# A change to a kernel

A Trainium2 kernel in Tile. Each change is traced through the code before it is run; then its result is given, and at the end why.

## The reference

~~~python
import math
import jax
import jax.numpy as jnp
from jax import lax
import numpy as np
D_MODEL = 1024
BATCH = 1
SEQ = 1024
DEPTH = 1
DEC_BATCH = 1
DEC_SEQ = 256
PAST_LEN = 128
D_CONV = D_MODEL
CONV_WIDTH = 3
D_MLSTM = D_MODEL
N_MLSTM_HEADS = 4
HEAD_DIM = D_MLSTM // N_MLSTM_HEADS
CHUNK = 128
N_GATE_SLOTS = 4
D_IN = 4 * D_CONV + 5 * D_MLSTM + N_GATE_SLOTS * N_MLSTM_HEADS + 2 * D_MODEL
EPS = 1e-6
NEG_BIG = -1e30
kernel_name = "hybrid_conv_mlstm_bidir_encoder"
def rms_norm(x, g):
    xf = x.astype(jnp.float32)
    y = xf * lax.rsqrt(jnp.mean(xf * xf, axis=-1, keepdims=True) + EPS)
    return (y * g.astype(jnp.float32)).astype(x.dtype)
def split_combined(p):
    sizes = [D_CONV, D_CONV, D_CONV, D_CONV,
             D_MLSTM, D_MLSTM, D_MLSTM, D_MLSTM, D_MLSTM,
             N_GATE_SLOTS * N_MLSTM_HEADS,
             2 * D_MODEL]
    idx = []
    acc = 0
    for s in sizes[:-1]:
        acc += s
        idx.append(acc)
    return jnp.split(p, idx, axis=-1)
def centred_dwconv3(u, w, b):
    up = jnp.pad(u, ((0, 0), (1, 1), (0, 0)))
    return up[:, :-2] * w[0] + up[:, 1:-1] * w[1] + up[:, 2:] * w[2] + b
def mlstm_chunkwise(q, k, v, i_pre, f_pre):
    bsz, seq, nh, d = q.shape
    nc = seq // CHUNK
    def chunks4(a):
        return a.reshape(bsz, nc, CHUNK, nh, d).transpose(1, 0, 3, 2, 4)
    def chunks3(a):
        return a.reshape(bsz, nc, CHUNK, nh).transpose(1, 0, 3, 2)
    logf = jax.nn.log_sigmoid(f_pre)
    mask = jnp.tril(jnp.ones((CHUNK, CHUNK), dtype=bool))
    def body(carry, inp):
        C, n, m = carry
        qc, kc, vc, ic, lfc = inp
        b = jnp.cumsum(lfc, axis=-1)
        Dlog = b[..., :, None] - b[..., None, :] + ic[..., None, :]
        Dlog = jnp.where(mask, Dlog, NEG_BIG)
        inter = b + m[..., None]
        m_t = jnp.maximum(jnp.max(Dlog, axis=-1), inter)
        Dexp = jnp.exp(Dlog - m_t[..., None])
        inter_w = jnp.exp(inter - m_t)
        S = jnp.einsum('bhtd,bhsd->bhts', qc, kc) * Dexp
        num = jnp.einsum('bhts,bhsd->bhtd', S, vc) + inter_w[..., None] * jnp.einsum('bhtd,bhde->bhte', qc, C)
        den_raw = jnp.sum(S, axis=-1) + inter_w * jnp.einsum('bhtd,bhd->bht', qc, n)
        den = jnp.maximum(jnp.abs(den_raw), jnp.exp(-m_t))
        h = num / den[..., None]
        bL = b[..., -1]
        a = bL[..., None] - b + ic
        m_new = jnp.maximum(bL + m, jnp.max(a, axis=-1))
        w = jnp.exp(a - m_new[..., None])
        decay = jnp.exp(bL + m - m_new)
        C_new = decay[..., None, None] * C + jnp.einsum('bhs,bhsd,bhse->bhde', w, kc, vc)
        n_new = decay[..., None] * n + jnp.einsum('bhs,bhsd->bhd', w, kc)
        return (C_new, n_new, m_new), h
    init = (jnp.zeros((bsz, nh, d, d), jnp.float32),
            jnp.zeros((bsz, nh, d), jnp.float32),
            jnp.zeros((bsz, nh), jnp.float32))
    _, hs = lax.scan(body, init, (chunks4(q), chunks4(k), chunks4(v), chunks3(i_pre), chunks3(logf)))
    return hs.transpose(1, 0, 3, 2, 4).reshape(bsz, seq, nh, d)
def mixer_layer(x, c, w_ada, b_ada, norm_g, w_in, b_gates, conv_w, conv_b, mh_norm_g,
                w_proj_conv, w_proj_mlstm, w_out):
    bsz, seq, _ = x.shape
    mod = c @ w_ada + b_ada
    shift, scale, gate = jnp.split(mod[:, None, :], 3, axis=-1)
    h = rms_norm(x, norm_g) * (1.0 + scale) + shift
    p = h @ w_in
    cb, cc, cx, cz, q, k, v, o, mz, gpre, gmerge = split_combined(p)
    y_conv = cb * centred_dwconv3(cc * cx, conv_w, conv_b) * jax.nn.silu(cz)
    qf = q.astype(jnp.float32).reshape(bsz, seq, N_MLSTM_HEADS, HEAD_DIM)
    kf = k.astype(jnp.float32).reshape(bsz, seq, N_MLSTM_HEADS, HEAD_DIM) * (HEAD_DIM ** -0.5)
    vf = v.astype(jnp.float32).reshape(bsz, seq, N_MLSTM_HEADS, HEAD_DIM)
    g = gpre.astype(jnp.float32).reshape(bsz, seq, N_GATE_SLOTS, N_MLSTM_HEADS) + b_gates.astype(jnp.float32)
    h_fwd = mlstm_chunkwise(qf, kf, vf, g[:, :, 0], g[:, :, 1])
    h_bwd = jnp.flip(mlstm_chunkwise(jnp.flip(qf, 1), jnp.flip(kf, 1), jnp.flip(vf, 1),
                                     jnp.flip(g[:, :, 2], 1), jnp.flip(g[:, :, 3], 1)), 1)
    hm = h_fwd + h_bwd
    hm = hm * lax.rsqrt(jnp.mean(hm * hm, axis=-1, keepdims=True) + EPS)
    hm = hm * mh_norm_g.astype(jnp.float32).reshape(N_MLSTM_HEADS, HEAD_DIM)
    hm = hm.reshape(bsz, seq, D_MLSTM).astype(x.dtype)
    y_m = jax.nn.sigmoid(o) * hm * jax.nn.silu(mz)
    g_conv, g_mlstm = jnp.split(jax.nn.sigmoid(gmerge), 2, axis=-1)
    merged = g_conv * (y_conv @ w_proj_conv) + g_mlstm * (y_m @ w_proj_mlstm)
    return x + gate * (merged @ w_out)
def setup_inputs(seed: int = 0) -> dict:
    key = jax.random.key(seed)
    ks = jax.random.split(key, 20)
    f32 = jnp.float32
    D = D_MODEL
    nrm = lambda k, shape, s: jax.random.normal(k, shape, f32) * s
    forget_base = 3.0 + jnp.linspace(0.0, 3.0, N_MLSTM_HEADS, dtype=f32)
    b_gates = jnp.stack([
        nrm(ks[0], (DEPTH, N_MLSTM_HEADS), 0.1),
        forget_base + nrm(ks[1], (DEPTH, N_MLSTM_HEADS), 0.1),
        nrm(ks[2], (DEPTH, N_MLSTM_HEADS), 0.1),
        forget_base + nrm(ks[3], (DEPTH, N_MLSTM_HEADS), 0.1),
    ], axis=1)
    return {
        "x_prompt": nrm(ks[4], (BATCH, SEQ, D), 1.0),
        "x_sample": nrm(ks[5], (DEC_BATCH, DEC_SEQ, D), 1.0),
        "c_prompt": nrm(ks[6], (BATCH, D), 1.0),
        "c_sample": nrm(ks[7], (DEC_BATCH, D), 1.0),
        "w_ada": nrm(ks[8], (DEPTH, D, 3 * D), 0.1 * D ** -0.5),
        "b_ada": nrm(ks[9], (DEPTH, 3 * D), 0.02),
        "norm_g": 1.0 + nrm(ks[10], (DEPTH, D), 0.02),
        "w_in": nrm(ks[11], (DEPTH, D, D_IN), D ** -0.5),
        "b_gates": b_gates,
        "conv_w": nrm(ks[12], (DEPTH, CONV_WIDTH, D_CONV), CONV_WIDTH ** -0.5),
        "conv_b": nrm(ks[13], (DEPTH, D_CONV), 0.02),
        "mh_norm_g": 1.0 + nrm(ks[14], (DEPTH, D_MLSTM), 0.02),
        "w_proj_conv": nrm(ks[15], (DEPTH, D_CONV, D), D_CONV ** -0.5),
        "w_proj_mlstm": nrm(ks[16], (DEPTH, D_MLSTM, D), D_MLSTM ** -0.5),
        "w_out": nrm(ks[17], (DEPTH, D, D), D ** -0.5),
        "final_norm_g": 1.0 + nrm(ks[18], (D,), 0.02),
    }
def reference(x_prompt, x_sample, c_prompt, c_sample, w_ada, b_ada, norm_g, w_in, b_gates,
              conv_w, conv_b, mh_norm_g, w_proj_conv, w_proj_mlstm, w_out, final_norm_g):
    def trunk(x, c):
        for l in range(DEPTH):
            x = mixer_layer(x, c, w_ada[l], b_ada[l], norm_g[l], w_in[l], b_gates[l], conv_w[l],
                            conv_b[l], mh_norm_g[l], w_proj_conv[l], w_proj_mlstm[l], w_out[l])
        return rms_norm(x, final_norm_g)
    y_prompt = trunk(x_prompt, c_prompt)
    y_sample = trunk(x_sample, c_sample)
    return (y_prompt, y_sample)
_drawn_inputs = setup_inputs
def setup_inputs(seed=0):
    import zlib
    import numpy as np
    out = dict(_drawn_inputs(seed))
    spreads = {}
    factors = {'b_ada': 6.929,
     'norm_g': 8.0,
     'b_gates': 4.101,
     'conv_b': 172.109,
     'mh_norm_g': 200.0,
     'w_proj_mlstm': 3.117,
     'final_norm_g': 22.149}
    for name, (base, spread) in spreads.items():
        noise = np.random.default_rng([zlib.crc32(name.encode()), seed]).standard_normal(out[name].shape)
        drawn = base * np.exp(spread * noise) if base else spread * noise
        out[name] = jnp.asarray(drawn.astype(out[name].dtype))
    for name, factor in factors.items():
        out[name] = (out[name] * factor).astype(out[name].dtype)
    return out
~~~

## The kernel

This version passes the check below. Parts that the changes do not touch are left out, as marked.

~~~python
from contextlib import ExitStack
from itertools import chain
import concourse.bass as bass
import concourse.tile as tile
from concourse import mybir
from concourse.masks import make_identity
from concourse._compat import with_exitstack
F32 = mybir.dt.float32
F32R = mybir.dt.float32r
AF = mybir.ActivationFunctionType
ALU = mybir.AluOpType
DRAM = bass.MemoryType.DRAM
PSUM = bass.MemoryType.PSUM
P = 128
D = 1024
KT = D // P
# ... lines 17 to 20 left out
NC = T // P
EPS = 1e-6
# ... lines 23 to 31 left out
def fp(ap):
    return ap.bitcast(F32)
class Board:
    HANDOFF, EACH, ISSUE, LAND, KB_US = .2, .04, .4, 2.2, 230.0
    SOON, AHEAD, FIRST = .25, 1.5, 0.0
# ... lines 37 to 43 stand in the diff
            if self.t is None:
                self.t = self.pool.tile(self.shape, self.dt, tag=self.tag, bufs=self.bufs, name=self.tag)
    class Op:
        pass
    def __init__(self):
        self.ops, self.step = [], 0
        self.writer, self.readers, self.places = {}, {}, {}
    def buf(self, pool, shape, dt, tag, bufs, t=None):
        b = self.Buf(pool, shape, dt, tag, bufs, t)
        self.places.setdefault((id(pool), tag), []).append(b)
        return b
    def op(self, eng, us, f, r=(), w=(), after=(), low=False, slack=0.0):
        o = self.Op()
        o.eng, o.us, o.f, o.low, o.step, o.n, o.played, o.slack = eng, us, f, low, self.step, len(self.ops), False, slack
        o.before = set(after)
# ... lines 59 to 71 left out
        o.bufs = list(dict.fromkeys(b for t in (*r, *w) for b in (t if isinstance(t, tuple) else (t,)) if isinstance(b, self.Buf)))
# ... lines 73 to 76 left out
    def order(self):
        free = dict.fromkeys(("PE", "DVE", "ACT", "POOL", "SP"), 0.0)
        lanes = free["SP"] = self.FIRST
        after, count = {}, {}
        for o in self.ops:
            o.before = {b for b in o.before if not b.played}
            count[o] = len(o.before)
            for b in sorted(o.before, key=lambda b: b.n):
                after.setdefault(b, []).append(o)
# ... lines 86 to 92 stand in the diff
        ready = [o for o in self.ops if not count[o]]
        at, res = {}, []
        def begin(o):
            t = free[o.eng]
            if o.low and o.eng == "SP":
                t = max(t, lanes - self.AHEAD)
            for b in o.before:
                t = max(t, b.end + (0.0 if b.eng == o.eng and b.eng != "SP" else self.HANDOFF + o.slack))
# ... lines 101 to 106 stand in the diff
            return t
        while ready:
            first = None
            can = []
            for o in ready:
                t = begin(o)
                if t is not None:
# ... lines 114 to 121 left out
            if eng == "SP":
# ... lines 123 to 126 left out
                o.end = free[eng] = t + o.us + self.EACH
            for b in o.bufs:
# ... lines 129 to 135 stand in the diff
                    spare[id(b.pool), b.tag].append(max(u.end for u in b.users if not u.played))
            res.append(o)
# ... lines 138 to 150 left out
        for key in list(self.places):
# ... lines 152 to 161 left out
):
    nc = tc.nc
    V, A, G, PE = nc.vector, nc.scalar, nc.gpsimd, nc.tensor
    dma = nc.sync.dma_start
# ... lines 166 to 174 left out
    const = ctx.enter_context(tc.tile_pool(name="const", bufs=1))
    dram = ctx.enter_context(tc.tile_pool(name="dram", bufs=1, space=DRAM))
# ... lines 177 to 181 left out
    yc_dr = [dram.tile([D, T], F32, name="yc_dr" + part) for part in "HL"]
    kn_dr = dram.tile([T, D], F32, name="kn_dr")
    ex_dr = dram.tile([NH * NC // 2, P, 4 * P], F32, name="ex_dr")
    ym_dr = dram.tile([D, T], F32, name="ym_dr")
    og_dr = dram.tile([D, T], F32, name="og_dr")
    th_dr = dram.tile([2 * D, T], F32, name="th_dr")
    qT_dr = dram.tile([D, T], F32, name="qT_dr")
# ... lines 189 to 195 stand in the diff
    G.memset(masks[:], 0.0)
    G.affine_select(out=masks[:, 0, :], in_=masks[:, 0, :], pattern=[[-1, P]], compare_op=ALU.is_ge,
                    fill=NEG, base=0, channel_multiplier=1)
    G.affine_select(out=masks[:, 1, :], in_=masks[:, 1, :], pattern=[[1, P]], compare_op=ALU.is_ge,
# ... lines 200 to 218 left out
    def load_pair(pool, src, ca, cb, bufs):
        raws = []
        for j in range(2):
            raw = pool.tile([P, 4, 2 * P], F32, tag="raw", bufs=bufs, name="raw")
# ... lines 223 to 229 left out
    def split_w(pool, src, eng, shape=(P, 4, P)):
        wh = pool.tile(list(shape), F32R, tag="wh", name="wh")
        wl = pool.tile(list(shape), F32R, tag="wl", name="wl")
# ... lines 233 to 235 left out
    s1 = const.tile([P, KT, 2], F32, name="s1")
    shf = const.tile([P, KT, 2], F32, name="shf")
    board = Board()
    op, buf = board.op, board.buf
    hand = ctx.enter_context(ExitStack())
    hand.enter_context(tc.manual_schedule(engines={e.engine for e in (V, A, G, PE, nc.sync)}))
    wp = ctx.enter_context(tc.tile_pool(name="wp", bufs=4))
    xstack = ctx.enter_context(ExitStack())
    cp = xstack.enter_context(tc.tile_pool(name="cp", bufs=5))
    xp = xstack.enter_context(tc.tile_pool(name="xp", bufs=17))
# ... lines 246 to 255 left out
    def load(kb, dst, src, r, w, low=False):
        op("SP", kb, lambda: dma(dst(), src), r=r, w=w, low=low)
    def store(kb, dst, src, r, w=()):
# ... lines 259 to 262 left out
        wh, wl = (buf(wp, list(shape), F32R, nm, 4) for nm in ("wh", "wl"))
        op("ACT", .63, lambda: A.copy(wh[:], src()), r=r, w=[wh])
        op("POOL", 1.4, lambda: G.tensor_tensor(out=wl[:], in0=src(), in1=fp(wh[:]), op=ALU.subtract), r=[*r, wh], w=[wl])
# ... lines 266 to 276 left out
        bs = []
# ... lines 278 to 287 left out
        bs = [[buf(xp, [P, TH2], F32R, "xt", 17) for _ in range(4)] for _ in range(2)]
# ... lines 289 to 295 left out
    rst, ssq = (const.tile([P, NC], F32, name=nm) for nm in ("rst", "ssq"))
    GROUPS = [range(0, 3), range(3, 5), range(5, 8), range(8, 10)]
    def both_parts(nm, src, ks=range(4)):
# ... lines 299 to 303 left out
            op("DVE", .83, lambda hi=hi, lo=lo, x=x: V.tensor_tensor(out=lo(), in0=x[:], in1=fp(hi()), op=ALU.subtract),
               r=[(x, 0), (x, 1), bh], w=[bl])
    def combine(out, a, b, o=ALU.subtract):
        for i in range(4):
            op("DVE", .83, lambda i=i: V.tensor_tensor(out=out[i][:], in0=a[i][:], in1=b[i][:], op=o),
               r=[(a[i], 0), (a[i], 1), (b[i], 0), (b[i], 1)], w=[(out[i], 0), (out[i], 1)])
# ... lines 310 to 328 left out
                    op("DVE", 1.3, lambda c=c, x=x, out=out: V.tensor_tensor_reduce(
                        out=out(), in0=x(), in1=x(), op0=ALU.mult,
                        op1=ALU.add, scale=1.0, scalar=0.0, accum_out=ssq[:, c:c + 1]), r=[tok], w=[jt, ("ssq", c)])
# ... lines 332 to 335 left out
            op("DVE", .2, lambda: V.tensor_scalar(out=ssq[:, s], in0=ssq[:, s], scalar1=1.0 / D, scalar2=EPS, op0=ALU.mult,
                                                  op1=ALU.add), r=sq, w=sq)
# ... lines 338 to 348 left out
                op("DVE", .75, lambda c=c, x=x: V.tensor_scalar(out=x(), in0=x(), scalar1=rst[:, c:c + 1], scalar2=None,
                                                                op0=ALU.mult), r=[tok, ("rst", cs[0])], w=[tok])
# ... lines 351 to 365 left out
                    op("DVE", .39 + .1 * len(cs), lambda px=px, dst=dst, d0=d0, sc=sc, sh=sh: V.tensor_scalar(
                        out=dst[:, d0:d0 + tn], in0=px[:, :tn], scalar1=sc, scalar2=sh, op0=ALU.mult, op1=ALU.add),
                       r=[px, tok], w=[(dst, int(d0 > 0))])
# ... lines 369 to 373 left out
        op("DVE", .15, lambda: V.tensor_copy(cz4()[:, :, 0:2], cv_), r=[ctok], w=[ctok])
# ... lines 375 to 398 left out
        half = (lambda i: ident[:, 64 * i:64 * i + 64].rearrange("p (j r) -> p j r", r=32)[:, :, 0:2])
        op("DVE", .15, lambda: V.tensor_tensor(out=sel[:], in0=half(0), in1=half(1), op=ALU.add), w=["sel"])
# ... lines 401 to 423 left out
            op("DVE", .65, lambda: V.tensor_copy(m[:].rearrange("p a b -> p (a b)"), t[:, hf, :]), r=[(t, hf)], w=[m])
# ... lines 425 to 429 left out
        def fetch(*items):
            for it in items:
                board.step = -20
                if it[0] == "x":
                    for c in GROUPS[it[1]]:
                        load_x(c)
                    board.step = -14 if it[1] < 2 else -5
                    norm_x(GROUPS[it[1]])
                elif it[0] == "r":
                    later_rows(True)
                elif it[0] == "w":
                    load_wa(it[1])
                    board.step = -18 + it[1] // 4 * 16
                    if it[1] < 7:
                        adaln(it[1])
                else:
                    early_load(*it)
        fetch(("w", 0), ("x", 0), ("w", 1), ("w", 2), ("r",), ("x", 1), ("w", 3), (0, 8))
        B11, B21, B12, B22 = (xt[jl] for jl in ((0, 0), (1, 0), (0, 1), (1, 1)))
        lows, highs = range(4), range(4, 8)
        for kt in lows:
# ... lines 451 to 460 left out
        for kt in lows:
# ... lines 462 to 466 left out
        for kt in lows:
# ... lines 468 to 500 left out
        at[0] = 12
    def qtile():
        return buf(rp, [P, TH2], F32, "q", 5)
    def big():
        return buf(rp, [P, T], F32, "big", 2)
# ... lines 506 to 510 left out
        A.activation(out, in_, AF.Tanh, bias=zero[:, 0:1], scale=0.5)
    def times_1p(out, th, x):
        V.scalar_tensor_tensor(out=out, in0=th, scalar=1.0, in1=x, op0=ALU.add, op1=ALU.mult)
# ... lines 514 to 535 left out
        def load(self):
            ca, cb = self.cols
            self.raw = [raw_tile() for _ in range(2)]
            for j, raw in enumerate(self.raw):
                if cb == ca + P:
                    load(512, lambda raw=raw: raw[:], win[:, 4 * j:4 * j + 4, ca:ca + 2 * P], (), [(raw, 0), (raw, 1)])
                else:
                    for i, c in enumerate((ca, cb)):
                        load(256, lambda raw=raw, i=i: raw[:, :, i * P:(i + 1) * P], win[:, 4 * j:4 * j + 4, c:c + P],
                             (), [(raw, i)])
# ... lines 546 to 550 left out
        def comb(self, x, y, o=ALU.subtract):
            t = buf(cp, [P, 4, P], F32, "comb", 5)
            op("DVE", .9, lambda: V.tensor_tensor(out=t[:], in0=x(), in1=y(), op=o), r=[x.tok, y.tok], w=[t])
            f = (lambda: t[:])
            f.tok = t
            return f
# ... lines 557 to 583 left out
        def plus(acc, t, dst=None):
            dst = dst or new_q()
            op("DVE", .82, lambda: V.tensor_tensor(out=two(dst()), in0=acc[:, :, 0:TQ], in1=two(t()), op=ALU.add),
               r=[acc, t.tok], w=[dst.tok])
            return dst
        def out(self, i, acc, t, spent=False):
            dst, then = self.o[i]
            if dst is not None:
                dst = dst()
            then(self.plus(acc, t, t if spent and dst is None else dst))
# ... lines 594 to 634 left out
    todo, made, at, lasts = [], {}, [0], []
    def add(st, jobs=None):
        todo.extend((st, i) for i in (range(len(st.jobs)) if jobs is None else jobs))
# ... lines 638 to 642 left out
        st, i = todo[k]
# ... lines 644 to 646 left out
        _, mv, take = st.jobs[i]
        acc = buf(psX, [P, 2, 512], F32, "acc", 3)
# ... lines 649 to 660 left out
    def advance(until):
        for k in range(at[0], until):
            go(k)
        at[0] = until
# ... lines 665 to 703 left out
            op("POOL", 1.65, lambda: G.tensor_tensor(out=dst(), in0=dst(), in1=t(), op=ALU.mult), r=[dst.tok, t.tok], w=[dst.tok])
# ... lines 705 to 738 left out
                    op("POOL", 1.6, lambda: G.tensor_tensor(out=cv().bitcast(F32R), in0=cv(), in1=H(), op=ALU.subtract),
                       r=[cv.tok, H.tok], w=[cv.tok])
# ... lines 741 to 768 left out
        places = [big() for _ in range(2)]
# ... lines 770 to 775 left out
        def parts():
            V.tensor_copy(gw()[:, :, 0:16], graw())
            V.tensor_tensor(out=gw()[:, :, 16:32], in0=graw(), in1=fp(gw()[:, :, 0:16]), op=ALU.subtract)
# ... lines 779 to 794 left out
        gb = Slice(a, lo_)
# ... lines 796 to 801 left out
            op("DVE", .82, lambda ps=ps, g=g: V.tensor_tensor(out=two(g()[0:32, :]), in0=head(ps), in1=two(gb()[0:32, :]), op=ALU.add),
               r=[ps, gb.tok], w=[g.tok])
# ... lines 804 to 817 left out
        places = [big(), big()]
# ... lines 819 to 856 left out
        then("DVE", .25)(lambda: V.scalar_tensor_tensor(out=e[:], in0=f, scalar=-1.0, in1=f, op0=ALU.mult, op1=ALU.min))
# ... lines 858 to 952 left out
        then("DVE", .2)(lambda: V.tensor_scalar(out=kind(3), in0=kind(3), scalar1=KSC, scalar2=None, op0=ALU.mult))
# ... lines 954 to 956 left out
        acc = (lambda: place[:, 0:2 * P].rearrange("p (s n) -> p s n", s=2))
        tok = (place, 0)
# ... lines 959 to 975 left out
            op("DVE", .3, lambda: V.tensor_scalar(out=acc()[0:1].rearrange("p s n -> p (s n)"), in0=total[0:1, 0:2 * P],
                                                  scalar1=0.5, scalar2=None, op0=ALU.mult), r=[total], w=[tok])
# ... lines 978 to 980 left out
    def weights(i):
# ... lines 982 to 987 left out
        for d in range(2):
            for j in range(2):
                op("ACT", .39, lambda d=d, j=j: A.activation(abc()[:, d, j, :], abc()[:, d, j, :], AF.Exp,
                                                             bias=gx[:, d, 2 * i + j:2 * i + j + 1], scale=1.0),
# ... lines 992 to 1002 left out
    ends = [len(todo)]
    for n in range(KT):
        add(og_pair(n))
        ends.append(len(todo))
    for j in range(KT):
        for st in conv_pairs(j):
            add(st)
# ... lines 1010 to 1016 stand in the diff
    advance(ends[0])
    board.step = at[0]
    recurrences()
# ... lines 1020 to 1190 left out
            def weigh(d):
                inter = 0.0
                if not self.alone(d, c):
                    inter = qcf[:, j, HD:HD + 1] if d == self.d else kept[i][:, slot(d, c), HD:HD + 1]
                V.tensor_tensor_reduce(out=abc[:, d, j, :], in0=pS[:, 0:P], in1=abc[:, d, j, :], op0=ALU.mult,
                                       op1=ALU.add, scale=KSC, scalar=inter, accum_out=den[:, j, d:d + 1])
# ... lines 1197 to 1261 left out
                def gated(db=db, py=py):
                    V.scalar_tensor_tensor(out=og[:, db, :], in0=py[:, :2 * P],
                                           scalar=mhq[:, 2 * h + db:2 * h + db + 1], in1=og[:, db, :],
                                           op0=ALU.mult, op1=ALU.mult)
# ... lines 1266 to 1408 left out
    for b in begun:
        b.open = True
    board.play()
    for b in begun:
        b.open = False
    mstack.close()
# ... lines 1415 to 1422 stand in the diff
        k = len(banks)
        if k % 2 == 0:
            banks.append(buf(*((psO, [P, 2, 512], F32, "acc", 3) if k % 8 < 6 else (psD, [P, 2, 512], F32, "acc", 1))))
# ... lines 1426 to 1432 left out
    B11, B21, T2 = (buf(mgp, [P, 2, 4, 512], F32R, nm, 1) for nm in ("b11", "b21", "t2"))
    ob0 = [buf(yq, [P, 2560], F32, tag, 1) for tag in ("y2", "y3")]
    for b in (*mgs[0], *mgs[1], B11, B21, T2, *ob0):
        b.open = True
    def split_into(hi, lo, src, r, wh, wl, eng="DVE"):
        op("ACT", .63, lambda: A.copy(hi(), src()), r=r, w=[wh])
        if eng == "DVE":
# ... lines 1440 to 1471 stand in the diff
        for k in range(4):
            raw = buf(thp, [P, TH2], F32, "th", 3)
            kt = 4 * n + k
            load(320, lambda raw=raw, kt=kt: raw[:], v[:, kt, 0:TH2], (), [raw], True)
            op("ACT", .8, lambda raw=raw, k=k: A.copy(y[0][:, k], raw[:]), r=[raw], w=[(y[0], k)])
            op("DVE", .83, lambda raw=raw, k=k: V.tensor_tensor(out=y[1][:, k], in0=raw[:], in1=fp(y[0][:, k]),
# ... lines 1478 to 1490 left out
    def merge(i, y):
# ... lines 1492 to 1497 left out
        for q in range(2):
            acc, tok = bank()
            qs = slice(q * TQ, (q + 1) * TQ)
            def mm(part, acc=acc, qs=qs):
                for kt in range(2 * part, 2 * part + 2):
                    wh, wl = (w[:, kt % 4, :] for w in ws[kt // 4])
# ... lines 1504 to 1519 left out
    def flat(ap):
        return ap.rearrange("p j (g c) -> p (j g) c", g=2)
    class Tokens:
# ... lines 1523 to 1533 left out
        def out_place(self, r, half):
            if self.before is None:
                b = ob0[r]
                return (lambda: b[:, half * 1024:(half + 1) * 1024].rearrange("p (k c) -> p k c", c=256)), [(b, half, j) for j in range(2)]
            ap, toks = self.before.places[r, half]
            return (lambda: ap()[:, 0:2 * self.n]), toks
        def load_x(self, r, half):
            ap, toks = self.out_place(r, half)
# ... lines 1542 to 1545 left out
        def splits(self, nm, place):
            ap, toks = place
            self.ws[nm] = []
            for j in range(self.n):
                wh, wl = (buf(wp, [P, 4, P], F32R, t, 4) for t in ("wh", "wl"))
# ... lines 1551 to 1553 left out
        def comb(self, out, a, b, o=ALU.subtract, pool=False):
            e = G if pool else V
            op("POOL" if pool else "DVE", (1.45 if pool else .62) * self.n, lambda: e.tensor_tensor(
                out=out[0](), in0=a[0](), in1=b[0](), op=o), r=[*a[1], *b[1]], w=out[1])
        def sums(self, pool=False):
            t = o_tile("raw")
            self.x1 = (lambda: t[:, 0:4 * self.w].rearrange("p (k c) -> p k c", k=4)), [t]
            p = self.places
            self.comb(self.x1, p[1, 0], p[1, 1], ALU.add, pool)
            self.comb(p[1, 0], p[0, 0], p[1, 0], pool=pool)
            self.comb(p[0, 0], self.x1, p[0, 0])
            return t
# ... lines 1566 to 1582 stand in the diff
        def copy_out(self, dst, tag):
            t = o_tile(tag)
            for j in range(self.n):
                ap, tok = dst[j]
                op("ACT", .57, lambda j=j, ap=ap: A.copy(t[:, j * 512:(j + 1) * 512], ap()), r=[tok], w=[(t, j)])
            return t
# ... lines 1589 to 1592 left out
        def plus(self, t, dst, out=None):
            board.step = step[0] - 2
            ap, toks = self.both(dst)
            out = out or t
            ts, os = ([(x, j) for j in range(self.n)] for x in (t, out))
            op("DVE", .62 * self.n, lambda: V.tensor_tensor(
                out=self.tile(out), in0=ap(), in1=self.tile(t), op=ALU.add), r=[*toks, *ts], w=os)
            return out
        def tile(self, t):
            return t[:, 0:512 * self.n].rearrange("p (j c) -> p j c", c=512)
        def gated(self, r, half, t, src=None, square=True, pool=False):
            board.step = step[0]
            e, eng, us = (G, "POOL", 1.5 * self.n) if pool else (V, "DVE", .62 * self.n)
            g = self.gate(r, half)
            ts = [(t, j) for j in range(self.n)]
            ap, toks = self.both(src) if src else ((lambda: self.tile(t)), ts)
            op(eng, us, lambda: e.tensor_tensor(
                out=self.tile(t), in0=ap(), in1=g[0]().unsqueeze(1).to_broadcast([P, self.n, 512]), op=ALU.mult),
               r=[*toks, g[1]], w=ts)
            oap, otoks = self.out_place(r, half)
            op(eng, us, lambda: e.tensor_tensor(
                out=oap(), in0=oap(), in1=t[:, 0:512 * self.n].rearrange("p (k c) -> p k c", c=256), op=ALU.add),
               r=[*otoks, *ts], w=otoks)
            if square:
                for j in range(self.n):
                    op("ACT", .62, lambda j=j: A.activation(
                        t[:, j * 512:(j + 1) * 512].rearrange("p (g c) -> p g c", g=2), oap()[:, 2 * j:2 * j + 2], AF.Square,
                        bias=zero[:, 0:1], scale=1.0, accum_out=self.ssq[r][:, j, half:half + 1]),
                       r=otoks, w=[(t, j), (self.ssq[r], j, half)])
        def gate(self, r, half):
            if self.r[r][0] >= 8:
                return (lambda: gbs[:, half * 512:(half + 1) * 512]), (gbs, half)
            return gbc[half]
# ... lines 1626 to 1628 left out
        def norm(self, r):
            board.step = step[0] + 4
            n, ssq = self.n, self.ssq[r]
# ... lines 1632 to 1635 left out
            def newton():
                v_, q_, t_ = v[:, 0:n], q[:, 0:n], t[:, 0:n]
# ... lines 1638 to 1645 left out
            for j, c in enumerate(self.r[r]):
                for half in range(2):
                    ap, toks = self.out_place(r, half)
# ... lines 1649 to 1653 left out
                    else:
                        op("DVE", .69, lambda j=j, half=half, ap=ap: V.scalar_tensor_tensor(
                            out=ap()[:, 2 * j:2 * j + 2], in0=ap()[:, 2 * j:2 * j + 2], scalar=q[:, j:j + 1],
                            in1=fng[:, half * 512:(half + 1) * 512].rearrange("p (g c) -> p g c", g=2), op0=ALU.mult, op1=ALU.mult),
                           r=[q, *mine, fng], w=mine)
                    op("SP", 256, lambda j=j, half=half, ap=ap, c=c: dma(
                        y_rows(c)[:, half * 512:(half + 1) * 512].rearrange("p (g c) -> p g c", g=2), ap()[:, 2 * j:2 * j + 2]),
                       r=mine)
    ym1 = []
    for i in range(2 * KT):
# ... lines 1664 to 1671 stand in the diff
    def o_tile(tag):
        return buf(wp, [P, 1024], F32, "raw", 3) if tag == "raw" else buf(og, [P, 1024], F32, "o", 2)
# ... lines 1674 to 1681 left out
    quad0.splits("a11", quad0.places[0, 0])
    x1_0 = quad0.sums()
    begun = [x1_0, *(t for w in quad0.ws["a11"] for t in w)]
    for b in begun:
        b.open = True
# ... lines 1687 to 1693 stand in the diff
    small = ctx.enter_context(tc.tile_pool(name="small", bufs=2))
# ... lines 1695 to 1703 stand in the diff
    t3 = fetch("t3")
    for half in range(2):
        op("SP", 256, lambda half=half: dma(gbs[:, half * 512:(half + 1) * 512],
                                            gb_dr[1, half * 512:(half + 1) * 512].partition_broadcast(P)), w=[(gbs, half)])
# ... lines 1708 to 1714 stand in the diff
        st.product(nm, rhs, dst, **kw)
        board.step = step[0] - 1
        step[0] += 1
    def parts(st, *nms, ahead=2):
        board.step = step[0] - 4
        for nm in nms:
            st.splits(nm, place(st, nm))
    def weigh(r, half):
        st.weighed.add((r, half))
        ap, toks = st.out_place(r, half)
        for j in range(st.n):
            mine = toks[j:j + 1] if st.n == 2 else toks
            op("POOL", 1.5, lambda j=j: G.tensor_tensor(
                out=ap()[:, 2 * j:2 * j + 2], in0=ap()[:, 2 * j:2 * j + 2], in1=fng[:, half * 512:(half + 1) * 512].rearrange("p (g c) -> p g c", g=2), op=ALU.mult),
               r=[*mine, fng], w=mine)
    for st, nxt in ((quad0, quad1), (quad1, pair)):
# ... lines 1731 to 1733 left out
        s1 = st.copy_out(b, "raw")
        parts(st, "a12")
        st.rest()
        parts(st, "s2")
        a = st.banks(psO)
        do(st, "a12", B21, a)
        parts(st, "s3")
        c = st.banks(psO)
        do(st, "s2", T2, c)
# ... lines 1743 to 1750 stand in the diff
        u3 = st.plus(u2, e, o_tile("raw"))
        b22 = fetch("b22")
# ... lines 1753 to 1758 stand in the diff
        parts(st, "s4")
        f = st.banks(psO)
# ... lines 1761 to 1773 stand in the diff
            t3 = fetch("t3")
# ... lines 1775 to 1831 stand in the diff
                                                          op=ALU.mult), r=[gb[i][0][1], gate0[1]], w=[(lt, i)])
        op("DVE", .42, lambda i=i, sl=sl: V.tensor_tensor(out=oap()[:, i], in0=oap()[:, i], in1=lt[:, sl], op=ALU.add),
# ... lines 1834 to 1842 stand in the diff
        V.tensor_scalar(out=t, in0=t, scalar1=-0.5, scalar2=1.5, op0=ALU.mult, op1=ALU.add)
        V.tensor_tensor(out=q, in0=t, in1=q, op=ALU.mult)
    op("ACT", .3, lambda: A.activation(q_[:], ms[:], AF.Sqrt, bias=zero[:, 0:1], scale=1.0), r=[ms], w=[q_])
# ... lines 1846 to 1855 stand in the diff
        V.tensor_tensor(out=v[:, 0:1], in0=ssq0[:, 0, 0:1], in1=ssq0[:, 0, 1:2], op=ALU.add)
        V.tensor_scalar(out=v[:, 0:1], in0=v[:, 0:1], scalar1=1.0 / D, scalar2=EPS, op0=ALU.mult, op1=ALU.add)
    op("DVE", .2, means, r=[(ssq0, 0, 0), (ssq0, 0, 1)], w=[v])
    op("ACT", .3, lambda: A.activation(q[:, 0:1], v[:, 0:1], AF.Sqrt, bias=zero[:, 0:1], scale=1.0), r=[v], w=[q])
# ... lines 1860 to 1866 stand in the diff
_INS = ['x_prompt', 'x_sample', 'c_prompt', 'c_sample', 'w_ada', 'b_ada', 'norm_g', 'w_in', 'b_gates',
        'conv_w', 'conv_b', 'mh_norm_g', 'w_proj_conv', 'w_proj_mlstm', 'w_out', 'final_norm_g']
# ... lines 1869 to 1888 left out
~~~

## The check

Each version is built for the chip and then run in the instruction-level simulator with its race detector on. The run must end, and the outputs must be finite and agree with the reference within bounds. A version can fail by a data race, a semaphore race, a deadlock, NaN or inf, wrong values, a read of memory that it has not written, or a refusal by the build. The simulator fills memory that was never written with NaN and refuses most reads of bytes that still belong to an earlier tile. Tile gives a tile its slot at its first write; tiles of one tag take their slots in the order in which the code first writes them, while other ready work may be reordered; a deadlock over slots is found when the kernel is built.

## Change 1, to the kernel above

~~~diff
--- before.py
+++ after.py
@@ -37,7 +37,7 @@
     class Buf:
         def __init__(self, pool, shape, dt, tag, bufs, t=None):
             self.pool, self.shape, self.dt, self.tag, self.bufs, self.t = pool, shape, dt, tag, bufs, t
-            self.users, self.held, self.open = [], t is not None, False
+            self.users, self.held, self.open, self.loose = [], t is not None, False, False
         def __getitem__(self, i):
             return self.t[i]
         def take(self):
@@ -86,7 +86,7 @@
         spare, turn, left = {}, {}, {}
         for key, bs in self.places.items():
             spare[key] = [0.0] * (bs[0].bufs - sum(b.held for b in bs))
-            turn[key] = [b for b in bs if not b.held]
+            turn[key] = [b for b in bs if not b.held and not b.loose]
         for o in self.ops:
             for b in o.bufs:
                 left[b] = left.get(b, 0) + 1
@@ -101,6 +101,11 @@
             for b in o.bufs:
                 if not b.held:
                     key = id(b.pool), b.tag
+                    if b.loose:
+                        if len(spare[key]) < 2:
+                            return None
+                        t = max(t, sorted(spare[key])[1] + self.HANDOFF)
+                        continue
                     if turn[key][0] is not b or not spare[key]:
                         return None
                     t = max(t, min(spare[key]) + self.HANDOFF)
@@ -129,7 +134,8 @@
                 if not b.held:
                     key = id(b.pool), b.tag
                     b.held = True
-                    turn[key].pop(0)
+                    if not b.loose:
+                        turn[key].pop(0)
                     spare[key].remove(min(spare[key]))
                 left[b] -= 1
                 if not left[b] and not b.open:
@@ -189,7 +195,7 @@
     kT_dr = dram.tile([D, T], F32, name="kT_dr")
     v_dr = dram.tile([T, D], F32, name="v_dr")
     p1_dr = dram.tile([2, P, TH2], F32, name="p1_dr")
-    late_dr = {nm: dram.tile([2, P, 4, 512], F32, name=nm + "_dr") for nm in ("t1", "t3", "t4", "b22")}
+    op_dr = {nm: dram.tile([2, P, 4, 512], F32, name=nm + "_dr") for nm in ("b11", "b21", "t2", "t1", "t3", "t4", "b22", "b12")}
     ident = const.tile([P, P], F32, name="ident")
     make_identity(nc, ident[:])
     masks = const.tile([P, 2, P], F32, name="masks")
@@ -1010,7 +1016,43 @@
     ends.append(len(todo))
     for st in head_pairs(range(1, NH)):
         add(st)
+    def out_weights():
+        for k in range(4):
+            places = [big() for _ in range(2)]
+            r11, r12, r21, r22 = raws = [((lambda b=places[i % 2], c=i // 2: b[:, c * 512:(c + 1) * 512]), (places[i % 2], i // 2))
+                                         for i in (0, 1, 2, 3)]
+            for i, (ap, tok) in enumerate(raws):
+                kt, n0 = k + 4 * (i // 2), 512 * (i % 2)
+                load(256, ap, w_out[0, kt * P:(kt + 1) * P, n0:n0 + 512], (), [tok], True)
+            def parts(nm, x):
+                wh, wl = (buf(wp, [P, 4, P], F32R, t, 4) for t in ("wh", "wl"))
+                wh.loose = wl.loose = True
+                def flat(t):
+                    return t[:].rearrange("p a b -> p (a b)")
+                op("ACT", .63, lambda: A.copy(flat(wh), x[0]()), r=[x[1]], w=[wh], low=True)
+                op("POOL", 1.4, lambda: G.tensor_tensor(out=flat(wl), in0=x[0](), in1=fp(flat(wh)), op=ALU.subtract),
+                   r=[x[1], wh], w=[wl], low=True)
+                for i, t in enumerate((wh, wl)):
+                    op("SP", 256, lambda i=i, t=t: dma(op_dr[nm][i, :, k], fp(flat(t))), r=[t], low=True)
+            def comb(out, x, y, o=ALU.subtract):
+                op("DVE", .69, lambda: V.tensor_tensor(out=out[0](), in0=x[0](), in1=y[0](), op=o), r=[x[1], y[1]], w=[out[1]],
+                   low=True)
+            yield parts("b22", r22)
+            yield parts("b12", r12)
+            comb(r22, r22, r12)
+            yield parts("t3", r22)
+            yield parts("b11", r11)
+            comb(r12, r12, r11)
+            yield parts("t1", r12)
+            yield parts("b21", r21)
+            comb(r11, r22, r11, ALU.add)
+            yield parts("t2", r11)
+            comb(r21, r21, r11)
+            yield parts("t4", r21)
     beginning()
+    advance(24)
+    for _ in out_weights():
+        advance(at[0] + 1)
     advance(ends[0] - 10)
     board.step = at[0]
     gate_inputs()
@@ -1415,8 +1457,6 @@
     bstack.close()
     psD, psO = (ctx.enter_context(tc.tile_pool(name=nm, bufs=n, space=PSUM)) for nm, n in (("psD", 1), ("psO", 3)))
     mgp = ctx.enter_context(tc.tile_pool(name="mgp", bufs=1))
-    prstack = ctx.enter_context(ExitStack())
-    pr = prstack.enter_context(tc.tile_pool(name="pr", bufs=7))
     zcp = hpstack.enter_context(tc.tile_pool(name="zcp", bufs=2, side="right"))
     banks = []
     def bank():
@@ -1440,32 +1480,10 @@
             op("DVE", .69, lambda: V.tensor_tensor(out=lo(), in0=src(), in1=fp(hi()), op=ALU.subtract), r=[*r, wh], w=[wl])
         else:
             op("POOL", 1.4, lambda: G.tensor_tensor(out=lo(), in0=src(), in1=fp(hi()), op=ALU.subtract), r=[*r, wh], w=[wl])
-    def prepare(k):
-        r11, r12, r21, r22 = raws = [buf(pr, [P, 512], F32, "pr", 7) for _ in range(4)]
-        for i, raw in enumerate(raws):
-            kt, n0 = k + 4 * (i // 2), 512 * (i % 2)
-            load(256, lambda raw=raw: raw[:], w_out[0, kt * P:(kt + 1) * P, n0:n0 + 512], (), [raw], True)
-        def kept_split(dst, x):
-            split_into(lambda: dst[:, 0, k], lambda: dst[:, 1, k], lambda: x[:], [x], (dst, 0, k), (dst, 1, k))
-        def away(nm, x, spent=True):
-            h = buf(pr, [P, 512], F32R, "pr", 7)
-            l = x if spent else buf(pr, [P, 512], F32R, "pr", 7)
-            split_into(lambda: h[:], lambda: l[:].bitcast(F32R), lambda: x[:], [x], h, l)
-            for i, t in enumerate((h, l)):
-                op("SP", 256, lambda i=i, t=t: dma(late_dr[nm][i, :, k], fp(t[:])), r=[t], w=[(nm, i, k)], low=True)
-        def comb(out, x, y, o=ALU.subtract):
-            op("DVE", .69, lambda: V.tensor_tensor(out=out[:], in0=x[:], in1=y[:], op=o), r=[x, y], w=[out])
-        kept_split(B11, r11)
-        kept_split(B21, r21)
-        away("b22", r22, False)
-        comb(r22, r22, r12)
-        comb(r12, r12, r11)
-        comb(r11, r22, r11, ALU.add)
-        away("t1", r12)
-        away("t3", r22)
-        kept_split(T2, r11)
-        comb(r21, r21, r11)
-        away("t4", r21)
+    def fetch_into(b, nm, ks=(0, 2), low=False):
+        for i in range(2):
+            for k in ks:
+                load(512, lambda i=i, k=k: fp(b[:, i, k:k + 2]), op_dr[nm][i, :, k:k + 2], (), [(b, i, k), (b, i, k + 1)], low)
     def second_ym(n):
         y = [buf(hp, [P, 4, TH2], F32R, ("b00", "b10")[n] + part, 1) for part in "HL"]
         v = ym_dr[:].rearrange("(k p) t -> p k t", p=P)
@@ -1566,17 +1584,17 @@
         def rest(self):
             board.step = step[0]
             self.comb(self.places[0, 1], self.places[0, 1], self.places[0, 0])
-        def product(self, nm, rhs, dst, cs=slice(0, 512)):
+        def product(self, nm, rhs, dst, cs=slice(0, 512), start=True, stop=True):
             for j in range(self.n):
                 ap, tok = dst[j]
                 wh, wl = self.ws[nm][j]
                 for k in range(4):
                     def mm(k=k, ap=ap, wh=wh, wl=wl):
                         m = ap()[:, 0:cs.stop - cs.start]
-                        PE.matmul(m, wh[:, k], rhs[:, 0, k, cs], start=k == 0, stop=False)
+                        PE.matmul(m, wh[:, k], rhs[:, 0, k, cs], start=start and k == 0, stop=False)
                         PE.matmul(m, wh[:, k], rhs[:, 1, k, cs], start=False, stop=False)
-                        PE.matmul(m, wl[:, k], rhs[:, 0, k, cs], start=False, stop=k == 3)
-                    op("PE", .72 * (cs.stop - cs.start) / 512, mm, r=[wh, wl, (rhs, 0, k), (rhs, 1, k)] + ([tok] if k else []), w=[tok])
+                        PE.matmul(m, wl[:, k], rhs[:, 0, k, cs], start=False, stop=stop and k == 3)
+                    op("PE", .72 * (cs.stop - cs.start) / 512, mm, r=[wh, wl, (rhs, 0, k), (rhs, 1, k)] + ([tok] if k or not start else []), w=[tok])
         def banks(self, pool):
             b = buf(pool, [P, 2, 512], F32, "acc", 1 if pool is psD else 3)
             return [((lambda j=j: b[:, j]), (b, j)) for j in range(2)][:self.n]
@@ -1664,8 +1682,9 @@
         board.step = i
         if i < 6 and i % 2 == 0 and i < 4:
             ym1.append(second_ym(i // 2))
-        if i in (4, 6, 9, 11):
-            prepare((4, 6, 9, 11).index(i))
+        if i in (5, 7, 9):
+            n_ = (5, 7, 9).index(i)
+            fetch_into((B11, B21, T2)[n_], ("b11", "b21", "t2")[n_], low=True)
         if i + 1 < 2 * KT:
             block_weights(i + 1)
         merge(i, ym0 if i < KT else ym1)
@@ -1687,7 +1706,6 @@
     board.play()
     for b in (*begun, *mgs[0], *mgs[1], B11, B21, T2, *ob0):
         b.open = False
-    prstack.close()
     hpstack.close()
     og = ctx.enter_context(tc.tile_pool(name="og", bufs=1))
     late = ctx.enter_context(tc.tile_pool(name="late", bufs=3, side="right"))
@@ -1695,9 +1713,7 @@
     gbs, fng = (buf(og, [P, D], F32, nm, 1) for nm in ("gbs", "fng"))
     def fetch(nm):
         b = buf(late, [P, 2, 4, 512], F32R, "late", 3)
-        for i in range(2):
-            for k in (0, 2):
-                load(512, lambda i=i, k=k: fp(b[:, i, k:k + 2]), late_dr[nm][i, :, k:k + 2], (), [(b, i, k), (b, i, k + 1)])
+        fetch_into(b, nm)
         return b
     quad1 = Tokens((0, 1), (2, 3), quad0)
     pair = Tokens((7,), (4,), quad1)
@@ -1708,7 +1724,7 @@
     t1, t4 = fetch("t1"), fetch("t4")
     load(512, lambda: fng[:], final_norm_g.partition_broadcast(P), (), [fng], True)
     def place(st, nm):
-        return {"a11": st.places[0, 0], "a12": st.places[0, 1], "a22": st.places[1, 1], "s1": getattr(st, "x1", None),
+        return {"a11": st.places[0, 0], "a12": st.places[0, 1], "a22": st.places[1, 1], "a21": st.places[1, 0], "s1": getattr(st, "x1", None),
                 "s2": st.places[0, 0], "s3": st.places[1, 0], "s4": st.places[0, 1]}[nm]
     def do(st, nm, rhs, dst, **kw):
         board.step = step[0]
@@ -1743,8 +1759,6 @@
         u2 = st.plus(s1, c, o_tile("o"))
         st.plus(s1, a)
         st.gated(0, 0, s1)
-        if st is quad1:
-            weigh(0, 0)
         parts(st, "s1")
         e = st.banks(psD)
         do(st, "s3", t3, e)
@@ -1753,6 +1767,8 @@
         parts(st, "a22")
         d = st.banks(psO)
         do(st, "s1", t1, d)
+        if st is quad1:
+            b12 = fetch("b12")
         w = st.plus(u3, d, o_tile("o"))
         st.plus(u2, d)
         st.gated(1, 1, w)
@@ -1761,13 +1777,12 @@
         do(st, "a22", t4, f)
         st.plus(u3, f)
         st.gated(1, 0, u3)
-        if st is quad1:
-            t3 = fetch("t3")
         for r, half in ((0, 0), (1, 0), (1, 1), (0, 1)):
             nxt.load_x(r, half)
         parts(nxt, "a11", ahead=1)
         board.step = step[0] - 1
-        nxt.sums(True)
+        if nxt is quad1:
+            nxt.sums()
         g = st.banks(psO)
         do(st, "s4", b22, g)
         if st is quad0:
@@ -1775,57 +1790,40 @@
         st.norm(1)
         st.plus(u2, g)
         st.gated(0, 1, u2)
-        if st is quad1:
-            weigh(0, 1)
         st.norm(0)
     st = pair
     st.scratch()
-    banks_ = [buf(pool, [P, 2, 512], F32, "acc", 1 if pool is psD else 3) for pool in (psO, psO, psO, psD)]
-    b, d, c, a, f, e, *gb = [[((lambda t=t, i=i: t[:, i]), (t, i))] for t in banks_ for i in range(2)]
+    banks_ = [buf(pool, [P, 2, 512], F32, "acc", 1 if pool is psD else 3) for pool in (psO, psO, psO)]
+    p0, p1, p2, _, *gb = [[((lambda t=t, i=i: t[:, i]), (t, i))] for t in banks_ for i in range(2)]
     def out(eng, ap, half, toks, c):
         q = y_rows(c)[:, half * 512:(half + 1) * 512].rearrange("p (g c) -> p g c", g=2)
         if eng == "ACT":
             op("ACT", .1, lambda: A.dma_start(q, ap()), r=toks)
         else:
             op("SP", 256, lambda: dma(q, ap()), r=toks)
-    do(st, "a11", B11, b)
-    s1 = st.copy_out(b, "raw")
-    parts(st, "s1", "s2")
-    do(st, "s1", t1, d)
-    t4 = fetch("t4")
-    parts(st, "a12")
-    do(st, "s2", T2, c)
-    st.rest()
-    u2 = st.plus(s1, c, o_tile("o"))
-    u4 = st.plus(u2, d, o_tile("raw"))
-    st.gated(0, 1, u4, square=False, pool=True)
-    parts(st, "s3")
-    do(st, "a12", B21, a)
-    st.plus(s1, a)
-    st.gated(0, 0, s1)
+    def both_halves(r, lhs, rhs, dst, **kw):
+        for i in range(2):
+            do(st, lhs[i], rhs[i], dst, start=i == 0, stop=i == 1, **kw)
+    left, right = ("a11", "a12"), ("a21", "a22")
+    parts(st, "a12", "a21", "a22")
+    both_halves(0, left, (B11, B21), p0)
+    st.gated(0, 0, o_tile("raw"), p0)
     weigh(0, 0)
-    parts(st, "s4")
-    do(st, "s3", t3, f)
-    u3 = st.plus(u2, f, o_tile("raw"))
-    w = st.plus(u3, d, o_tile("o"))
-    st.gated(1, 1, w)
-    weigh(1, 1)
-    st.gated(1, 0, u3, square=False)
-    parts(st, "a22")
-    do(st, "s4", b22, e)
-    t = o_tile("o")
-    st.gated(0, 1, t, e)
-    weigh(0, 1)
+    both_halves(1, right, (B11, B21), p1)
+    st.gated(1, 0, o_tile("raw"), p1)
+    weigh(1, 0)
+    both_halves(0, left, (b12, b22), p2)
+    st.gated(0, 1, o_tile("raw"), p2)
     ms, q_, t_ = (buf(small, [P, 1], F32, "l" + nm, 1) for nm in "mqt")
     ssq, ssq0 = st.ssq[1], st.ssq[0]
-    op("DVE", .1, lambda: V.tensor_scalar(out=ms[:], in0=ssq[:, 0, 1:2], scalar1=1.0 / D, scalar2=EPS, op0=ALU.mult,
-                                          op1=ALU.add), r=[(ssq, 0, 1)], w=[ms])
+    op("DVE", .1, lambda: V.tensor_scalar(out=ms[:], in0=ssq[:, 0, 0:1], scalar1=1.0 / D, scalar2=EPS, op0=ALU.mult,
+                                          op1=ALU.add), r=[(ssq, 0, 0)], w=[ms])
     lt = o_tile("raw")
-    oap, otoks = st.out_place(1, 0)
-    hap, htoks = st.out_place(1, 1)
-    gate0 = st.gate(1, 0)
+    oap, otoks = st.out_place(1, 1)
+    hap, htoks = st.out_place(1, 0)
+    gate0 = st.gate(1, 1)
     for i in range(2):
-        do(st, "a22", t4, gb[i], cs=slice(256 * i, 256 * i + 256))
+        both_halves(1, right, (b12, b22), gb[i], cs=slice(256 * i, 256 * i + 256))
         board.step = step[0] - 2
         sl = slice(256 * i, 256 * i + 256)
         op("DVE", .37, lambda i=i, sl=sl: V.tensor_tensor(out=lt[:, sl], in0=gb[i][0][0]()[:, 0:256], in1=gate0[0]()[:, sl],
@@ -1834,9 +1832,9 @@
            r=[*otoks, (lt, i)], w=otoks)
         op("DVE", .42, lambda i=i, sl=sl: V.tensor_tensor_reduce(
             out=lt[:, sl], in0=oap()[:, i], in1=oap()[:, i], op0=ALU.mult, op1=ALU.add, scale=1.0, scalar=0.0,
-            accum_out=ssq[:, 0, 2 * i:2 * i + 1]), r=otoks, w=[(lt, i), (ssq, 0, 2 * i)])
-        op("DVE", .1, lambda i=i: V.scalar_tensor_tensor(out=ms[:], in0=ssq[:, 0, 2 * i:2 * i + 1], scalar=1.0 / D, in1=ms[:],
-                                                         op0=ALU.mult, op1=ALU.add), r=[(ssq, 0, 2 * i), ms], w=[ms])
+            accum_out=ssq[:, 0, 1 + i:2 + i]), r=otoks, w=[(lt, i), (ssq, 0, 1 + i)])
+        op("DVE", .1, lambda i=i: V.scalar_tensor_tensor(out=ms[:], in0=ssq[:, 0, 1 + i:2 + i], scalar=1.0 / D, in1=ms[:],
+                                                         op0=ALU.mult, op1=ALU.add), r=[(ssq, 0, 1 + i), ms], w=[ms])
     def newton(v, q, t):
         V.reciprocal(q, q)
         V.scalar_tensor_tensor(out=t, in0=q, scalar=q, in1=v, op0=ALU.mult, op1=ALU.mult)
@@ -1846,10 +1844,10 @@
     op("DVE", .4, lambda: newton(ms[:], q_[:], t_[:]), r=[ms, q_], w=[q_, t_])
     op("ACT", .57, lambda: A.activation(hap(), hap(), AF.Copy, bias=0.0, scale=q_[:, 0:1]), r=[q_, *htoks], w=htoks)
     op("DVE", .69, lambda: V.scalar_tensor_tensor(
-        out=oap(), in0=oap(), scalar=q_[:, 0:1], in1=fng[:, 0:512].rearrange("p (g c) -> p g c", g=2), op0=ALU.mult,
+        out=oap(), in0=oap(), scalar=q_[:, 0:1], in1=fng[:, 512:1024].rearrange("p (g c) -> p g c", g=2), op0=ALU.mult,
         op1=ALU.mult), r=[q_, fng, *otoks], w=otoks)
-    out("ACT", hap, 1, htoks, 4)
-    out("SP", oap, 0, otoks, 4)
+    out("ACT", hap, 0, htoks, 4)
+    out("SP", oap, 1, otoks, 4)
     board.step = step[0] - 2
     v, q, t = (buf(small, [P, 2], F32, nm, 2) for nm in ("v", "q", "t"))
     def means():
@@ -1860,7 +1858,12 @@
     op("DVE", .4, lambda: newton(v[:, 0:1], q[:, 0:1], t[:, 0:1]), r=[v, q], w=[q, t])
     for half in range(2):
         ap, toks = st.out_place(0, half)
-        op("ACT", .57, lambda ap=ap: A.activation(ap(), ap(), AF.Copy, bias=0.0, scale=q[:, 0:1]), r=[q, *toks], w=toks)
+        if half == 0:
+            op("ACT", .57, lambda ap=ap: A.activation(ap(), ap(), AF.Copy, bias=0.0, scale=q[:, 0:1]), r=[q, *toks], w=toks)
+        else:
+            op("DVE", .69, lambda ap=ap: V.scalar_tensor_tensor(
+                out=ap(), in0=ap(), scalar=q[:, 0:1], in1=fng[:, 512:1024].rearrange("p (g c) -> p g c", g=2), op0=ALU.mult,
+                op1=ALU.mult), r=[q, fng, *toks], w=toks)
         out("SP", ap, half, toks, 7)
     board.play()
     hand.close()
~~~

### Trace

1. The hunks, in order.
 - `Buf` gains `loose`.
 - `turn` in `order` omits loose buffers.
 - `begin` lets a loose buffer start only with two spare slots.
 - The commit code pops `turn` only for ordered buffers.
 - `late_dr` (four names) becomes `op_dr` (eight names), each `[2, P, 4, 512]` in DRAM.
 - `out_weights` is a new generator. It uses `big()` places, `wh`/`wl` of `wp`, and DMA stores to `op_dr`, interleaved with `advance`.
 - The pool `pr` and `prepare` go; `fetch_into` loads B11, B21, T2 and the late operands.
 - `product` gains `start`/`stop`.
 - `prepare` at i = 4, 6, 9, 11 becomes `fetch_into` at i = 5, 7, 9.
 - `place` gains `a21`.
 - quad1 loses its `weigh` calls and its t3 fetch, and fetches b12.
 - The pair group drops the seven-product scheme for eight direct half products, with halves and statistics columns renamed.
 - The last normalisation splits by half.

2. Loose slots. Tags `wh` and `wl` are separate keys, four slots each. A loose buffer needs `len(spare[key]) < 2` to be false, so it leaves one slot for the ordered ones. Could a loose `wh` be held while its `wl` cannot start? With one ordered `wl` held, three are spare and the loose `wl` starts. With three ordered `wl` held, one is spare, and the loose one waits until ordered work frees another. Progress could fail, for example, if ordered work needs four `wh` at once while a loose `wh` is held. The ordered consumers in that phase are in left-out lines, so this is not decided. On commit, `if not b.loose: turn[key].pop(0)` matches the filtered list, so an ordered buffer is not popped by mistake.

3. The arithmetic of `out_weights`. For k = 0: i = 0 gives kt 0, column 0 (r11); i = 1 gives kt 0, column 512 (r12); i = 2 gives kt 4, column 0 (r21); i = 3 gives kt 4, column 512 (r22). The places are (p0, 0), (p1, 0), (p0, 1), (p1, 1). These are disjoint 512-column ranges, and columns 0:1024 fit within the T columns of a `big` tile if T = 1280, from SEQ 1024 plus DEC_SEQ 256 (its definition is left out). `r22 - r12` is T3, `r12 - r11` is T1, `r22 + r11` is T2, and `r21 - r11` is the negated T4. The removed code formed the same values. b22 and b12 are split before r22 and r12 change, and b11 and b21 before r11 and r21 change. Token reads and writes on the places keep that order. The operands are SBUF tiles, legal for ACT, DVE and GpSimd.

4. When do the closures run? `op(...)` stores the function: `o.eng, o.us, o.f, ... = eng, us, f, ...`. A `Buf` has `t` None until `take`, so `flat(wh)`, which slices `t[:]`, can only be evaluated in `play`. The functions are therefore called long after they are recorded. Each free name needs a value fixed at recording time.
 - `load(256, ap, w_out[0, kt * P:...], ...)`: the source is sliced eagerly, and `ap` binds `b` and `c` by default. Correct for each k.
 - The ACT and POOL lambdas use `wh`, `wl`, `x`, which are local to each call of `parts`. Correct.
 - `comb` uses its own parameters. Correct.
 - The store is `lambda i=i, t=t: dma(op_dr[nm][i, :, k], fp(flat(t)))`. `nm` is a parameter of `parts`, and `i` and `t` are defaults. `k` is neither; it is the loop variable of `for k in range(4)` in the generator.

5. Does anything freeze `k`? In the removed code, `k` was the parameter of `prepare(k)`, a new cell for each call. Here one generator frame has one cell for all four trips. Eight yields per trip give 32 resumes. `for _ in out_weights(): advance(at[0] + 1)` runs the generator to its end, leaving the cell at 3. Could a play come between the trips? The loop body only calls `advance`, whose printed body is `for k in range(at[0], until): go(k)`, with its own local `k`. The lines of `go` that are printed pick a job and create an `acc` buffer. The first printed `board.play()` comes after `recurrences()`, with the `begun` buffers open. On the printed lines, every store executes with k = 3.

6. By hand, for b11 at play time.
 - Trip 0: the high part, meant for `op_dr["b11"][0, :, 0]`, goes to `[0, :, 3]`.
 - Trip 1: to `[0, :, 3]` again.
 - Trips 2 and 3: likewise.
 - The low parts all go to `[1, :, 3]`.
 Indices 0, 1 and 2 of both parts are never written, and all eight names behave alike. The four writes to index 3 overlap, but Tile tracks accesses to the DRAM tile and orders them, so they are not the failure.

7. Are those bytes written elsewhere? The removed `prepare` was the only other writer of late operands, and `kept_split` into B11, B21 and T2 has gone too. The printed code has no other writer of `op_dr`.

8. The first reader. At i = 5, `fetch_into(B11, "b11", low=True)` with `ks=(0, 2)` loads `op_dr["b11"][i, :, 0:2]` and then `[i, :, 2:4]`. The first load takes only unwritten bytes. The second takes one unwritten block and one written. Store/load order is not in doubt: the recordings at this loop belong to a later play than the one holding the stores, and Tile adds the DRAM dependency. The data was simply never put there. The DRAM tile has been written at index 3, and it is not another tile's memory. This load therefore reads the simulator's fill, which is NaN.

9. Where it goes. `product("a11", B11, ...)` for quad0 runs `PE.matmul(m, wh[:, k], rhs[:, 0, k, cs], ...)` from k = 0. NaN enters the PSUM accumulation, then `copy_out`, `plus`, `gated` and both outputs.

10. The rest, briefly. Late slots (three): t3, t1 and t4 are held; b22 takes t3's slot after product `s3`, and the refetched t3 takes it back after `s4`. In quad1, b22 takes t3's slot again, and b12 is requested after t1's last product. That closes.

11. The pair products: C11 = a11·B11 + a12·B21 into half 0 of row group 0, C21 in p1, C12 with b12 and b22, and C22 in `gb`. `if nxt is quad1: nxt.sums()` leaves the pair's quadrants raw, as direct products need. In `both_halves`, only the first product has `start` at k = 0 and only the last has `stop`. `r` includes `tok` when `not start`, so the second product is ordered after the first. p0 and p1 share a tile but not a 2 KiB bank, since each `[:, i]` is 512 fp32. As the Trainium skill's PSUM page states, a first matmul clears bits only in its own bank, so neither group disturbs the other.

12. The statistics. `ms` starts from column 0, written by `gated(1, 0)`, and then adds columns 1 and 2, written by the two `accum_out` slices. Row group 0 sums columns 0 and 1. `weigh` is applied to (0, 0) and (1, 0), which are later only scaled by `q`; the unweighed halves multiply by `fng[:, 512:1024]`. This is consistent.

13. Weighing. The slot policy has one open point, in left-out lines, that is only possible. The late-bound `k` holds on every schedule, because it fixes addresses rather than timing. Three quarters of every staged operand is unwritten DRAM that the simulator fills with NaN, and the first product in the output stage reads it. The forecast is NaN on the way to the outputs; the underlying cause is a read of never-written memory.

Verdict before the run: it produces NaN or inf (chance of passing: 4 in 100).

### Result

The version produced NaN or inf.

~~~text
NonfiniteError: b11_dr_77 has 131072 nan elements, 100%
~~~

## Trying a fix

Steps 5, 6 and 8 found this fault. In `NonfiniteError: b11_dr_77 has 131072 nan elements, 100%`, the count is 128 × 2 × 512, one `fetch_into` load of blocks 0:2, wholly unwritten. The store's lambda must keep each trip's `k` when it is recorded.

~~~diff
--- before.py
+++ after.py
@@ -1034,5 +1034,5 @@
                    r=[x[1], wh], w=[wl], low=True)
                 for i, t in enumerate((wh, wl)):
-                    op("SP", 256, lambda i=i, t=t: dma(op_dr[nm][i, :, k], fp(flat(t))), r=[t], low=True)
+                    op("SP", 256, lambda i=i, t=t, k=k: dma(op_dr[nm][i, :, k], fp(flat(t))), r=[t], low=True)
             def comb(out, x, y, o=ALU.subtract):
                 op("DVE", .69, lambda: V.tensor_tensor(out=out[0](), in0=x[0](), in1=y[0](), op=o), r=[x[1], y[1]], w=[out[1]],
~~~

With `k=k`, each call of `parts` fixes its own block, so four trips fill indices 0 to 3 of both parts of all eight names. The patch adds no buffer, space or operation. The remaining risk is a second fault the NaN hid: wrong values in the pair's direct products. Steps 11 and 12 found those products and their statistics consistent, so a pass is likely. Chance of passing: 85 in 100.

The patched version passed the check.

The run confirms that fixing `k` when the lambda is recorded cures the fault. It bears out the forecast: the pair's direct products agreed with the reference within bounds, though the patched version was not run on a chip. It adds no order and keeps all of the change. The printed lines show no other lambda in `out_weights` that misses its loop variable.

## Why change 1 failed

The rule is Python's: a closure reads a free variable when it is called, not when it is made. That `k` is such a variable is from the code. That the call comes only at `board.play()` follows from `op` storing `f` and from `Buf.t` being None until `take`; the body of `play` is left out, and the two runs bear it out. Before the change `k` was the parameter of `prepare(k)`, a fresh cell per call, which protected the same kind of store.

A chip would be harmed too (not run). The wrong addresses are in the program, so the products would use whatever DRAM held at indices 0, 1 and 2, and the blocks of trips 0 to 2 would be lost.

The trace in hindsight. The trace's forecast was right. Step 5 decided it by finding that `k` has one cell and ends at 3; steps 6 and 8 gave the unwritten indices and the load that meets them.

Step 13 is false where it says "the first product in the output stage reads it": the first reader is the DMA load of `op_dr["b11"][i, :, 0:2]`, as step 8 has it, and the message names the DRAM tile. The path in step 9 through PSUM to both outputs is therefore not what the failing run shows.

Step 2's slot doubt rested on left-out lines. The patched version keeps `wh.loose = wl.loose = True` and was built and passed, so that policy does not deadlock in this kernel. Its pass also supports steps 10 to 12, in the simulator. Step 3's value of T still rests on a left-out line.

To carry over. When a function with its index as a parameter is turned into a generator or loop that records deferred lambdas, check that each lambda that may be called after its trip has its own value of every loop variable it uses, the destination index included. A default argument or a parameter of a function called once per trip gives it that.
